# Fox/mLSTM decay tiles: gate sums for all token tiles batched into shared matmuls, with padded gate buffers, per-tile evacuation and a reordered pair schedule

A Trainium2 kernel in raw Bass, reviewed for correctness before it was run.

## The reference

~~~python
import jax, jax.numpy as jnp
from jax import lax
import numpy as np
D_MODEL = 1024
BATCH = 1
SEQ = 512
DEPTH = 1
CHUNK = 64
Q_BLOCK = 128
FOX_HEADS = D_MODEL // 128
FOX_HD = 64
FOX_W = FOX_HEADS * FOX_HD
ML_HEADS = 4
ML_HD = D_MODEL // 8
ML_W = ML_HEADS * ML_HD
CONV_K = 4
N_MEM = 256
X_HEADS = 4
X_HD = D_MODEL // X_HEADS
D_FF = 4 * D_MODEL
N_BRANCH = 2
EPS = 1e-6
SPLIT_SIZES = (FOX_W, FOX_W, FOX_W, FOX_HEADS,
               2 * ML_W, ML_W, ML_W, ML_HEADS, ML_HEADS,
               N_BRANCH * D_MODEL)
IN_WIDTH = sum(SPLIT_SIZES)
SPLIT_POINTS = tuple(int(s) for s in np.cumsum(SPLIT_SIZES)[:-1])
kernel_name = "hybrid_fox_mlstm_gated_trunk"
def rms_norm(x, g):
    xf = x.astype(jnp.float32)
    y = xf * lax.rsqrt(jnp.mean(xf * xf, axis=-1, keepdims=True) + EPS)
    return (y * g.astype(jnp.float32)).astype(x.dtype)
def causal_conv(u, w, b):
    S = u.shape[1]
    up = jnp.pad(u, ((0, 0), (CONV_K - 1, 0), (0, 0)))
    out = b
    for j in range(CONV_K):
        out = out + w[j] * up[:, j:j + S]
    return out
def fox_attention(q, k, v, fpre):
    B, S, H, d = q.shape
    nq = S // Q_BLOCK
    f32 = jnp.float32
    qf = q.astype(f32).transpose(0, 2, 1, 3) * (d ** -0.5)
    kf = k.astype(f32).transpose(0, 2, 1, 3)
    vf = v.astype(f32).transpose(0, 2, 1, 3)
    c = jnp.cumsum(jax.nn.log_sigmoid(fpre.astype(f32)), axis=1).transpose(0, 2, 1)
    qb = qf.reshape(B, H, nq, Q_BLOCK, d).transpose(2, 0, 1, 3, 4)
    cb = c.reshape(B, H, nq, Q_BLOCK).transpose(2, 0, 1, 3)
    kpos = jnp.arange(S)
    def block(args):
        qi, ci, i = args
        qpos = i * Q_BLOCK + jnp.arange(Q_BLOCK)
        logits = jnp.einsum('bhqd,bhkd->bhqk', qi, kf) + ci[..., :, None] - c[..., None, :]
        logits = jnp.where(kpos[None, :] <= qpos[:, None], logits, -jnp.inf)
        p = jax.nn.softmax(logits, axis=-1)
        return jnp.einsum('bhqk,bhkd->bhqd', p, vf)
    o = lax.map(block, (qb, cb, jnp.arange(nq)))
    return o.transpose(1, 0, 3, 2, 4).reshape(B, S, H * d)
def mlstm_chunkwise(q, k, v, ipre, fpre):
    B, S, H, d = q.shape
    L = CHUNK
    nc = S // L
    f32 = jnp.float32
    def chunked(t):
        return t.astype(f32).transpose(0, 2, 1, 3).reshape(B, H, nc, L, d)
    qc, kc, vc = chunked(q), chunked(k) * (d ** -0.5), chunked(v)
    ig = ipre.astype(f32).transpose(0, 2, 1).reshape(B, H, nc, L)
    logf = jax.nn.log_sigmoid(fpre.astype(f32)).transpose(0, 2, 1).reshape(B, H, nc, L)
    bcum = jnp.cumsum(logf, axis=-1)
    bL = bcum[..., -1]
    a = bL[..., None] - bcum + ig
    m_loc = jnp.max(a, axis=-1)
    wloc = jnp.exp(a - m_loc[..., None])
    C_loc = jnp.einsum('bhcl,bhcld,bhcle->bhcde', wloc, kc, vc)
    n_loc = jnp.einsum('bhcl,bhcld->bhcd', wloc, kc)
    def step(carry, xs):
        C, n, m = carry
        bl, ml, Cl, nl = xs
        m_new = jnp.maximum(bl + m, ml)
        s_old = jnp.exp(bl + m - m_new)
        s_loc = jnp.exp(ml - m_new)
        C_new = s_old[..., None, None] * C + s_loc[..., None, None] * Cl
        n_new = s_old[..., None] * n + s_loc[..., None] * nl
        return (C_new, n_new, m_new), (C, n, m)
    init = (jnp.zeros((B, H, d, d), f32), jnp.zeros((B, H, d), f32), jnp.zeros((B, H), f32))
    xs = (jnp.moveaxis(bL, 2, 0), jnp.moveaxis(m_loc, 2, 0),
          jnp.moveaxis(C_loc, 2, 0), jnp.moveaxis(n_loc, 2, 0))
    _, (C_prev, n_prev, m_prev) = lax.scan(step, init, xs)
    C_prev = jnp.moveaxis(C_prev, 0, 2)
    n_prev = jnp.moveaxis(n_prev, 0, 2)
    m_prev = jnp.moveaxis(m_prev, 0, 2)
    tri = jnp.tril(jnp.ones((L, L), dtype=bool))
    Dlog = bcum[..., :, None] - bcum[..., None, :] + ig[..., None, :]
    Dlog = jnp.where(tri, Dlog, -jnp.inf)
    inter_log = bcum + m_prev[..., None]
    m_t = jnp.maximum(inter_log, jnp.max(Dlog, axis=-1))
    Dw = jnp.exp(Dlog - m_t[..., None])
    inter_w = jnp.exp(inter_log - m_t)
    sqk = jnp.einsum('bhcld,bhcsd->bhcls', qc, kc) * Dw
    num = inter_w[..., None] * jnp.einsum('bhcld,bhcde->bhcle', qc, C_prev) \
        + jnp.einsum('bhcls,bhcse->bhcle', sqk, vc)
    den = inter_w * jnp.einsum('bhcld,bhcd->bhcl', qc, n_prev) + jnp.sum(sqk, axis=-1)
    h = num / jnp.maximum(jnp.abs(den), jnp.exp(-m_t))[..., None]
    return h.reshape(B, H, S, d).transpose(0, 2, 1, 3)
def cross_attention(hn, memn, wq, wkv, wo):
    B, S, _ = hn.shape
    q = (hn @ wq).reshape(B, S, X_HEADS, X_HD)
    kv = memn @ wkv
    k, v = jnp.split(kv, 2, axis=-1)
    k = k.reshape(B, -1, X_HEADS, X_HD)
    v = v.reshape(B, -1, X_HEADS, X_HD)
    logits = jnp.einsum('bqhd,bkhd->bhqk', q, k).astype(jnp.float32) * (X_HD ** -0.5)
    p = jax.nn.softmax(logits, axis=-1).astype(v.dtype)
    o = jnp.einsum('bhqk,bkhd->bqhd', p, v).reshape(B, S, D_MODEL)
    return o @ wo
def setup_inputs(seed: int = 0) -> dict:
    key = jax.random.key(seed)
    ks = jax.random.split(key, 32)
    f32 = jnp.float32
    def nrm(k, shape, fan_in):
        return jax.random.normal(k, shape, f32) * (fan_in ** -0.5)
    def gain(k, shape):
        return 1.0 + 0.02 * jax.random.normal(k, shape, f32)
    return {
        "x": jax.random.normal(ks[0], (BATCH, SEQ, D_MODEL), f32),
        "mem": jax.random.normal(ks[1], (BATCH, N_MEM, D_MODEL), f32),
        "norm_mix": gain(ks[2], (DEPTH, D_MODEL)),
        "norm_xattn": gain(ks[3], (DEPTH, D_MODEL)),
        "norm_mem": gain(ks[4], (DEPTH, D_MODEL)),
        "norm_mlp": gain(ks[5], (DEPTH, D_MODEL)),
        "w_in": nrm(ks[6], (DEPTH, D_MODEL, IN_WIDTH), D_MODEL),
        "b_fox_f": jax.random.uniform(ks[7], (DEPTH, FOX_HEADS), f32, 2.0, 5.0),
        "b_mlstm_i": 0.1 * jax.random.normal(ks[8], (DEPTH, ML_HEADS), f32),
        "b_mlstm_f": jax.random.uniform(ks[9], (DEPTH, ML_HEADS), f32, 3.0, 6.0),
        "b_gate": 0.01 * jax.random.normal(ks[10], (DEPTH, N_BRANCH * D_MODEL), f32),
        "conv_w": nrm(ks[11], (DEPTH, CONV_K, 2 * ML_W), CONV_K),
        "conv_b": 0.01 * jax.random.normal(ks[12], (DEPTH, 2 * ML_W), f32),
        "mlstm_norm": gain(ks[13], (DEPTH, ML_W)),
        "w_up_fox": nrm(ks[14], (DEPTH, FOX_W, D_MODEL), FOX_W),
        "w_up_mlstm": nrm(ks[15], (DEPTH, ML_W, D_MODEL), ML_W),
        "w_mix_out": nrm(ks[16], (DEPTH, D_MODEL, D_MODEL), D_MODEL),
        "w_xq": nrm(ks[17], (DEPTH, D_MODEL, D_MODEL), D_MODEL),
        "w_xkv": nrm(ks[18], (DEPTH, D_MODEL, 2 * D_MODEL), D_MODEL),
        "w_xo": nrm(ks[19], (DEPTH, D_MODEL, D_MODEL), D_MODEL),
        "w_mlp_in": nrm(ks[20], (DEPTH, D_MODEL, D_FF), D_MODEL),
        "w_mlp_out": nrm(ks[21], (DEPTH, D_FF, D_MODEL), D_FF),
        "norm_final": gain(ks[22], (D_MODEL,)),
    }
def reference(x, mem, norm_mix, norm_xattn, norm_mem, norm_mlp, w_in, b_fox_f, b_mlstm_i,
              b_mlstm_f, b_gate, conv_w, conv_b, mlstm_norm, w_up_fox, w_up_mlstm, w_mix_out,
              w_xq, w_xkv, w_xo, w_mlp_in, w_mlp_out, norm_final):
    B, S, _ = x.shape
    h = x
    for l in range(DEPTH):
        xn = rms_norm(h, norm_mix[l])
        proj = xn @ w_in[l]
        fq, fk, fv, ff, mqk, mv, mo, mi, mf, gpre = jnp.split(proj, SPLIT_POINTS, axis=-1)
        y_fox = fox_attention(fq.reshape(B, S, FOX_HEADS, FOX_HD),
                              fk.reshape(B, S, FOX_HEADS, FOX_HD),
                              fv.reshape(B, S, FOX_HEADS, FOX_HD),
                              ff + b_fox_f[l]).astype(h.dtype)
        qk = jax.nn.silu(causal_conv(mqk, conv_w[l], conv_b[l]))
        mq, mk = jnp.split(qk, 2, axis=-1)
        hm = mlstm_chunkwise(mq.reshape(B, S, ML_HEADS, ML_HD),
                             mk.reshape(B, S, ML_HEADS, ML_HD),
                             mv.reshape(B, S, ML_HEADS, ML_HD),
                             mi + b_mlstm_i[l], mf + b_mlstm_f[l])
        hm = hm * lax.rsqrt(jnp.mean(hm * hm, axis=-1, keepdims=True) + EPS)
        hm = hm.reshape(B, S, ML_W) * mlstm_norm[l].astype(jnp.float32)
        y_ml = (hm * jax.nn.sigmoid(mo.astype(jnp.float32))).astype(h.dtype)
        g = jax.nn.sigmoid(gpre + b_gate[l])
        g_fox, g_ml = jnp.split(g, 2, axis=-1)
        merged = g_fox * (y_fox @ w_up_fox[l]) + g_ml * (y_ml @ w_up_mlstm[l])
        h = h + merged @ w_mix_out[l]
        hn = rms_norm(h, norm_xattn[l])
        memn = rms_norm(mem, norm_mem[l])
        h = h + cross_attention(hn, memn, w_xq[l], w_xkv[l], w_xo[l])
        hn = rms_norm(h, norm_mlp[l])
        a = jax.nn.relu(hn @ w_mlp_in[l])
        h = h + (a * a) @ w_mlp_out[l]
    return rms_norm(h, norm_final)
_drawn_inputs = setup_inputs
def setup_inputs(seed=0):
    import zlib
    import numpy as np
    out = dict(_drawn_inputs(seed))
    spreads = {}
    factors = {'norm_mix': 4.647,
     'norm_xattn': 8.0,
     'norm_mem': 8.0,
     'norm_mlp': 9.179,
     'b_mlstm_i': 64.0,
     'b_gate': 8.0,
     'conv_b': 24.327,
     'mlstm_norm': 8.0,
     'norm_final': 22.46}
    for name, (base, spread) in spreads.items():
        noise = np.random.default_rng([zlib.crc32(name.encode()), seed]).standard_normal(out[name].shape)
        drawn = base * np.exp(spread * noise) if base else spread * noise
        out[name] = __import__('jax').numpy.asarray(drawn.astype(out[name].dtype))
    for name, factor in factors.items():
        out[name] = (out[name] * factor).astype(out[name].dtype)
    return out
~~~

## The kernel before

This version passed the check below.

Parts that the change does not touch are left out, as marked.

~~~python
from contextlib import ExitStack
import concourse.bass as bass
from concourse import mybir
F32 = mybir.dt.float32
F32R = mybir.dt.float32r
BF16 = mybir.dt.bfloat16
I32 = mybir.dt.int32
ALU = mybir.AluOpType
ACT = mybir.ActivationFunctionType
AX_X = mybir.AxisListType.X
P = 128
TOK = 512
NT = TOK // P
DM = 1024
KT = DM // P
FF = 4 * DM
MEM = 256
FOX_HEADS, FOX_HD = 8, 64
ML_HEADS, ML_HD = 4, 128
X_HEADS, X_HD = 4, 256
HALF_W = 512
CONV_K = 4
EPS = 1e-6
SEED = float(0x5F3759DF - 2 ** 30 - 2 ** 22)
HIDE = -1e30
C_FQ, C_FK, C_FV, C_FF = 0, 512, 1024, 1536
C_MQ, C_MK, C_MV, C_MO, C_MI, C_GF, C_GM = 1544, 2056, 2568, 3080, 3592, 3600, 4624
RING = 12
EDGE = 256
LOT = 4
STAGES = 3
WARM_UP = (6, 9)
LAST = FF // DM - 1
PRODUCTS = 7
PRODUCT = ((0, 0), (1, 0), (2, 0), (4, 2), (3, 1), (5, 3), (6, 0))
SUMMED = {1: (1, 0), 4: (2, 1), 2: (2, 0), 6: (3, 0)}
PAIRS = FOX_HEADS // 2
N_FOX = PAIRS * NT
N_ML = ML_HEADS * NT
N_X = X_HEADS * NT
X0 = N_ML
KB = 1024
ALIGN = 512
def make_units():
    u = [
        ("fox_v", "w_in", 0, KT, C_FV, NT),
        ("fox_q", "w_in", 0, KT, C_FQ, 4),
        ("fox_k", "w_in", 0, KT, C_FK, 4),
        ("conv_q", "w_in", 0, KT, C_MQ, 4),
        ("conv_k", "w_in", 0, KT, C_MK, 4),
        ("ml_v", "w_in", 0, KT, C_MV, NT),
        ("ml_o", "w_in", 0, KT, C_MO, 4),
        ("gate_fox0", "w_in", 0, KT, C_GF, 4),
        ("gate_ml0", "w_in", 0, KT, C_GM, 4),
# ... lines 55 to 83 left out
UNITS = make_units()
UNIT = {u[0]: n for n, u in enumerate(UNITS)}
# ... lines 86 to 108 left out
HALVES = make_halves()
HALF_AT = {h[:3]: i for i, h in enumerate(HALVES)}
FIRST_HALF = {h[0]: i for i, h in reversed(list(enumerate(HALVES)))}
# ... lines 112 to 154 left out
LOTS, LOT_OF, FREED, SUM_NO = make_lots()
LOADS = [sum(1 for x in LOTS[:i + 1] if x[3] == LOTS[i][3]) for i in range(len(LOTS))]
# ... lines 157 to 164 left out
def make_steps():
    steps = []
    at = {}
    def before(h, *what):
        at.setdefault(h, ([], []))[0].extend(what)
    def after(h, *what):
# ... lines 171 to 174 left out
              ("split_weights", 2), ("norm", 1), ("split_weights", 3), ("norm_root", 1), ("norm_scale", 1)]
    after(1, ("norm_turn", 1), ("norm_split", 1), ("norm", 2))
    after(2, ("norm_turn", 2), ("norm_split", 2), ("norm", 3))
    after(4, ("norm_turn", 3), ("norm_split", 3), ("split_weights", 4), ("split_weights", 5))
    before(first("fox_q") + 2, ("parameters", 0))
    before(first("fox_q") + 4, ("gates", 0))
    after(first("fox_q") + 4, ("gate_rows", 0))
    before(first("fox_k") - 2, ("gate_turn", 0))
    before(first("conv_q") - 4, ("decay", 0))
    h0 = first("conv_q") - 1
    pair_at = [h0 + 2 * t for t in range(N_FOX)]
    for t in range(N_FOX):
        before(pair_at[t] + 4, ("pair_turn", t))
    for t in range(N_FOX):
        before(pair_at[t] + 6, ("pair_values", t))
    for t in range(N_FOX):
        before(pair_at[t], ("pair_scores", t))
        after(pair_at[t], ("pair_exp", t))
        after(pair_at[t] + 1, ("pair_norm", t))
    for t in range(N_FOX):
        after(pair_at[t] + 4, ("pair_turned", t))
    place = [pair_at[-1] + 6 + t for t in range(X0)]
    for t in range(X0):
        before(place[t] + 4, ("values", t))
    for t in range(X0):
        before(place[t] + 2, ("turn", t))
    for t in range(X0):
# ... lines 202 to 319 left out
def trunk(nc, x, mem, norm_mix, norm_xattn, norm_mem, norm_mlp, w_in, b_fox_f, b_mlstm_i, b_mlstm_f,
# ... lines 321 to 325 left out
    with ExitStack() as ctx:
        def sem(name):
            return ctx.enter_context(nc.semaphore(name))
        def sb(name, shape, dt=F32):
            return ctx.enter_context(nc.sbuf_tensor(name, shape, dt))
# ... lines 331 to 335 left out
        pick_row = sb("pick_row", [P, 16])
        n_param = CONV_K * KT + KT + 2 * KT + ML_HEADS
        param_rows = sb("param_rows", [n_param, P])
        param = sb("param", [P, n_param])
        conv_taps = param[:, 0:CONV_K * KT].rearrange("p (j c) -> p c j", j=CONV_K)
        conv_bias = param[:, CONV_K * KT:CONV_K * KT + KT]
        gate_bias = param[:, CONV_K * KT + KT:CONV_K * KT + 3 * KT]
        ml_gain = param[:, CONV_K * KT + 3 * KT:n_param]
        bias16 = sb("bias16", [P, 16])
        gate16 = sb("gate16", [P, NT, 16])
        w16_both = sb("w16_both", [P, KT, 48], F32R)
        soft16 = sb("soft16", [P, 3, NT, rows])
        forget = sb("forget", [P, NT, rows])
        enter = sb("enter", [P, NT, rows])
        c_tile = sb("c_tile", [P, NT, rows])
        c_all = sb("c_all", [P, NT, rows])
        stat = sb("stat", [P, 2, 8])
        first_sum, first_mean = sb("first_sum", [P, NT]), sb("first_mean", [P, NT])
        second_sum = sb("second_sum", [P, 1])
        gain_rows = sb("gain_rows", [KT, P])
        gain_col = sb("gain_col", [P, KT])
        first_bias = sb("first_bias", [P, NT])
        eps = sb("eps", [P, 1])
        peak = sb("peak", [P, 2])
        total = sb("total", [P, 2])
        pair_total = sb("pair_total", [P, 2, 2])
# ... lines 362 to 387 left out
        conv_th = at("conv_th", 66.25, [P, 2, TOK])
        gate_rows = at("gate_rows", 66.25, [48, TOK])
        gate_m = at("gate_m", 58, [P, 4, TOK])
        ml_h = at("ml_h", 66.25, [P, ML_HD * NT])
        ml_h2 = at("ml_h2", 68.25, [P, ML_HD * NT])
        gate_f = at("gate_f", 70.5, [P, KT, TOK])
        ml_th = at("ml_th", 86.5, [P, 4, TOK])
        w16 = at("w16", 94.5, [P, KT, 16])
        upto = at("upto", 86.5, [P, P])
        beyond = at("beyond", 87, [P, P])
        minus1 = at("minus1", 87.5, [P, P])
        ones = at("ones", 88, [P, P])
        x_tok = at("x_tok", 24, [P, NT, DM])
        scaled = at("scaled", 72, [P, 2, DM])
        row_a = at("row_a", 80, [P, DM])
        row_b = at("row_b", 92, [P, DM])
        act2_hi, act2_lo = at("act2_hi", 0, [P, KT, TOK], F32R), at("act2_lo", 16, [P, KT, TOK], F32R)
        mem_k = at("mem_k", 32, [P, KT, MEM])
        h_tok = at("h_tok", 40, [P, NT, DM])
        mem_hi, mem_lo = at("mem_hi", 56, [P, KT, MEM], F32R), at("mem_lo", 64, [P, KT, MEM], F32R)
        mem_v = at("mem_v", 84, [P, MEM // P, DM])
        mem_tok = at("mem_tok", 86.5, [P, MEM // P, DM])
        x_prob = at("x_prob", 72, [P, 2, MEM])
        x_q = at("x_q", A1, [P, KT, TOK])
        x_prob_t = at("x_prob_t", A1 + 16, [P, X_HEADS, MEM // P, TOK])
# ... lines 413 to 419 left out
        two = [ctx.enter_context(nc.psum_tensor(f"bank{2 * i}", [P, 2, 512], F32)) for i in range(4)]
# ... lines 421 to 432 left out
        s_high = sem("s_high")
        s_low = sem("s_low")
        s_wsum = sem("s_wsum")
        s_fold, s_combined = sem("s_fold"), sem("s_combined")
        s_half = sem("s_half")
        s_taken = [sem("s_taken0"), sem("s_taken1")]
        s_squares, s_scaled, s_nturn = sem("s_squares"), sem("s_scaled"), sem("s_nturn")
        s_nhigh, s_nlow = sem("s_nhigh"), sem("s_nlow")
        s_w16 = sem("s_w16")
        s_grows, s_gturn = sem("s_grows"), sem("s_gturn")
        s_gate = sem("s_gate")
        s_gabs, s_gexp, s_gln, s_forget = sem("s_gabs"), sem("s_gexp"), sem("s_gln"), sem("s_forget")
        s_rows, s_dhigh, s_dlow, s_sums = sem("s_rows"), sem("s_dhigh"), sem("s_dlow"), sem("s_sums")
        s_qhigh = sem("s_qhigh")
        s_fscore, s_fpeak, s_fexp, s_fprob = sem("s_fscore"), sem("s_fpeak"), sem("s_fexp"), sem("s_fprob")
        s_fturn, s_fpt, s_fvalue = sem("s_fturn"), sem("s_fpt"), sem("s_fvalue")
        s_score, s_peak, s_exp, s_prob = sem("s_score"), sem("s_peak"), sem("s_exp"), sem("s_prob")
        s_pturn, s_pt, s_value = sem("s_pturn"), sem("s_pt"), sem("s_value")
        s_yfh, s_yfl = sem("s_yfh"), sem("s_yfl")
        s_emt, s_hm = sem("s_emt"), sem("s_hm")
        s_numer = sem("s_numer")
        s_mturn, s_mgate, s_ymh, s_yml = sem("s_mturn"), sem("s_mgate"), sem("s_ymh"), sem("s_yml")
        s_conv_u = sem("s_conv_u")
        s_acc, s_tanh, s_silu = sem("s_acc"), sem("s_tanh"), sem("s_silu")
        s_merged, s_merh, s_merl = sem("s_merged"), sem("s_merh"), sem("s_merl")
# ... lines 458 to 481 left out
            return bank[6 + j % 2 if j in (2, 3) else g % 2]
        def stage_pair(pair):
            lot, e, _ = LOT_OF[pair]
            return stage[LOTS[lot][3]][:, 2 * e:2 * e + 2, :]
        def lot_landed(eng, lot):
            eng.wait_ge(s_lot[LOTS[lot][3]], 16 * LOADS[lot])
        def folds(r, q, m):
            return 2 * PRODUCTS * r + 2 * q + m + 1
        def x_bank(h, d):
            return bank[(6 if h < X_HEADS - 1 else 2) + d]
        def decay_at(i):
            return P * i * (i + 1) // 2
        n_norm = 3 * NT + 2
        def norm_source(n):
            if n < NT:
                return x_tok[:, n, :]
            if n < NT + 2:
                return mem_tok[:, n - NT, :]
            return h_tok[:, (n - NT - 2) % NT, :]
        def by_square_root(n):
            return n < NT or n >= 2 * NT + 2
        def seeds(n):
            return n + 1 if n < NT else n - NT - 1
        def norm_gains(n):
            return ((row_a, s_row_a, 1), (row_b, s_row_b, 1), (row_a, s_row_a, 2),
# ... lines 507 to 564 left out
        def _(pool):
            n = 0
            def fill(ins):
                nonlocal n
                ins.then_inc(s_const, 1)
# ... lines 570 to 574 left out
            fill(pool.affine_select(out=ident[:], in_=ident[:], compare_op=ALU.not_equal, fill=1.0, base=0,
                                    pattern=[[-1, P]], channel_multiplier=1))
            assert n == N_IDENT
            fill(pool.memset(ident_b[:], 0.0))
            fill(pool.memset(hide_b[:], 0.0))
            fill(pool.memset(upto[:], 1.0))
            fill(pool.memset(beyond[:], -1.0))
            fill(pool.memset(minus1[:], -1.0))
            fill(pool.memset(pick_row[:], 0.0))
            fill(pool.memset(decay[:].bitcast(F32), 0.0))
            fill(pool.memset(conv_u[:], 0.0))
            fill(pool.memset(enter[:], 0.0))
            fill(pool.memset(w16_both[:].bitcast(F32), 0.0))
            pool.wait_ge(s_const, n)
            fill(pool.affine_select(out=ident_b[:], in_=ident_b[:], compare_op=ALU.not_equal, fill=1.0, base=0,
                                    pattern=[[-1, P]], channel_multiplier=1))
            fill(pool.affine_select(out=hide_b[:], in_=hide_b[:], compare_op=ALU.is_ge, fill=HIDE, base=0,
                                    pattern=[[-1, P]], channel_multiplier=1))
            fill(pool.affine_select(out=upto[:], in_=upto[:], compare_op=ALU.is_ge, fill=0.0, base=0,
                                    pattern=[[1, P]], channel_multiplier=-1))
            fill(pool.affine_select(out=beyond[:], in_=beyond[:], compare_op=ALU.is_gt, fill=0.0, base=0,
                                    pattern=[[-1, P]], channel_multiplier=1))
            for r in (0, 32, 64, 96):
                pool.wait_ge(s_const, n)
                fill(pool.affine_select(out=pick_row[:], in_=pick_row[:], compare_op=ALU.not_equal, fill=1.0,
# ... lines 600 to 604 left out
            def small(dst, src):
                nonlocal n_small
                with nc.allow_non_contiguous_dma(reason="small parameters"):
                    pool.dma_start(dst, src, allow_slow_non_contiguous=True).then_inc(s_small, 16)
                n_small += 1
            pool.wait_ge(s_xt[NT - 1], 16)
# ... lines 611 to 632 left out
        def _(act):
            def copy(dst, src, **k):
                return act.activation(dst, src, ACT.Copy, **k)
            def high_weights(pair):
# ... lines 637 to 646 left out
                if gain_of(pair, 0) is None:
                    copy(w_hi[:, r:r + 2, :], stage_pair(pair)).then_inc(s_high, 1)
                    return
                if pair == 0:
# ... lines 651 to 654 left out
            def take(g):
# ... lines 656 to 663 left out
                elif k == "fox_k":
                    copy(fk_hi[:, j, :], b[:]).then_inc(s_qhigh, 1)
                elif k == "fox_v":
                    copy(fox_v[:, j, :], b[:]).then_inc(free, 1)
                elif k == "ml_v":
                    copy(ml_v[:, j, :], b[:]).then_inc(free, 1)
                elif k in ("conv_q", "conv_k"):
                    c = j + (4 if k == "conv_k" else 0)
                    if c == 0:
                        act.wait_ge(s_const, N_CONST)
                    if c >= 2:
                        act.wait_ge(s_acc, c - 1)
                    copy(conv_u[:, c % 2, 3:3 + TOK], b[:]).then_inc(s_conv_u, 1)
                    if c >= 2:
                        act.wait_ge(s_silu, c - 1)
# ... lines 679 to 693 left out
                elif k == "mem_k":
                    copy(mem_k[:, 4 * order(n) + j, :], b[:, 0:MEM]).then_inc(free, 1)
                elif k == "x_q":
                    act.activation(x_q[:, 4 * order(n) + j, :], b[:], ACT.Copy, scale=X_HD ** -0.5).then_inc(free, 1)
                elif k == "mem_v":
                    copy(mem_v[:, j, HALF_W * order(n):HALF_W * (order(n) + 1)], b[:]).then_inc(free, 1)
                elif k == "mlp_in":
                    a = 4 * order(n) + j
# ... lines 702 to 706 left out
                    toks = slice(0, TOK // 2 if t % 2 == 0 and a < KT * LAST else TOK)
                    copy(act2_hi[:, t, toks], ff[:, t, toks]).then_inc(s_ah, 1)
            def norm(n):
                if n < NT:
# ... lines 711 to 764 left out
            for step, n in steps:
# ... lines 766 to 786 left out
                elif step == "act_sums":
                    u = n % 4
                    act.wait_ge(s_asum, 3 * n + 1)
                    copy(act2_hi[:, 2 * u, TOK // 2:TOK], ff[:, 2 * u + 1, TOK // 2:TOK]).then_inc(s_sh, 1)
                    act.wait_ge(s_asum, 3 * n + 2)
                    copy(sa_hi[:, u, :], ff[:, 2 * u, :]).then_inc(s_sh, 1)
                    act.wait_ge(s_asum, 3 * n + 3)
                    copy(sb_hi[:, u, :], ff[:, 2 * u + 1, 0:TOK // 2]).then_inc(s_sh, 1)
                elif step == "conv_tanh":
                    act.wait_ge(s_acc, n + 1)
                    act.activation(conv_th[:, n % 2, :], conv_acc[:, n % 2, :], ACT.Tanh).then_inc(s_tanh, 1)
                elif step == "gate_rows":
                    act.wait_ge(s_gate, 1)
                    copy(gate_rows[:], bank[6][0:48, :]).then_inc(s_grows, 1)
                elif step == "gate_turn":
                    act.wait_ge(s_gabs, 1)
                    act.activation(soft16[:, 1], soft16[:, 0], ACT.Exp, scale=-1.0).then_inc(s_gexp, 1)
                    act.wait_ge(s_gexp, 1)
                    act.activation(soft16[:, 2], soft16[:, 1], ACT.Ln, bias=1.0).then_inc(s_gln, 1)
                elif step == "decay":
                    for i in range(NT):
                        act.wait_ge(s_rows, i + 1)
                        copy(decay[0:rows, decay_at(i):decay_at(i + 1)], bank[2 + i][0:rows, 0:P * (i + 1)])\
                            .then_inc(s_dhigh, 1)
                elif step == "pair_exp":
                    keys = P * (n % NT + 1)
                    act.wait_ge(s_fpeak, n + 1)
                    if n >= 2:
                        act.wait_ge(s_fturn, n - 1)
                    for d in range(2):
                        act.activation((prob, prob_b)[n % 2][:, d, 0:keys], bank[2 + d][:, 0:keys], ACT.Exp,
                                       bias=peak[:, d:d + 1],
                                       accum_out=pair_total[:, n % 2, d:d + 1]).then_inc(s_fexp, 1)
                elif step == "pair_turned":
                    keys = P * (n % NT + 1)
                    act.wait_ge(s_fturn, n + 1)
                    if n >= 1:
                        act.wait_ge(s_fvalue, n)
                    copy(prob_t[:, :, 0:keys], two[2][:, :, 0:keys]).then_inc(s_fpt, 1)
                elif step == "probs" and n < X0:
                    _, _, keys = task(n)
# ... lines 828 to 839 left out
                elif step == "turned" and n < X0:
# ... lines 841 to 844 left out
                    else:
                        act.wait_ge(s_fvalue, N_FOX)
                    copy(prob_t[:, n % 2, 0:keys], bank[4][:, 0:keys]).then_inc(s_pt, 1)
                elif step == "turned":
                    h, i = (n - X0) // NT, n % NT
# ... lines 850 to 852 left out
                elif step == "fox_split":
                    act.wait_ge(s_fvalue, NT * (n + 1))
                    copy(yf_hi[:, n, :], bank[6 + n % 2][:]).then_inc(s_yfh, 1)
                elif step == "ml_quotient":
                    act.wait_ge(s_prob, NT * (n + 1))
# ... lines 858 to 868 left out
                elif step == "x_split":
                    for d in range(2):
                        act.wait_ge(s_xv, 2 * n + d + 1)
                        copy(act2_hi[:, 2 * n + d, :], x_bank(n, d)[:]).then_inc(s_oh, 1)
        @block.vector
        def _(dve):
            links = [0]
            def link(ins):
                links[0] += 1
                ins.then_inc(s_chain, 1)
                dve.wait_ge(s_chain, links[0])
            def inverse_root(dst, half, tmp):
                link(dve.tensor_scalar(dst.bitcast(I32), half.bitcast(I32), -0.5, SEED, ALU.mult, ALU.add))
                for trip in range(3):
# ... lines 883 to 887 left out
                    link(dve.scalar_tensor_tensor(dst, tmp, 1.5, dst, ALU.add, ALU.mult))
            def root_of(n, dst, half, tmp, done=None):
                dve.wait_ge(s_seed, seeds(n))
                link(dve.reciprocal(dst, stat[:, n % 2, 5:6]))
# ... lines 892 to 900 left out
            def low_weights(pair):
                dve.wait_ge(s_high, pair + 1)
                r = (2 * pair) % RING
                if gain_of(pair, 0) is None:
                    dve.tensor_tensor(w_lo[:, r:r + 2, :], stage_pair(pair), w_hi[:, r:r + 2, :].bitcast(F32),
                                      ALU.subtract).then_inc(s_low, 1)
                    return
                for d in range(2):
# ... lines 909 to 911 left out
            def weight_sum(pair):
# ... lines 913 to 923 left out
                dve.tensor_tensor(dst, stage[LOTS[plus][3]][:, rows, :], stage[LOTS[minus][3]][:, rows, :],
                                  ALU.subtract).then_inc(s_wsum, 1)
            def quarter(h, c):
                return h_tok[:, 2 * h:2 * h + 2, HALF_W * c:HALF_W * (c + 1)]
            def fold(i):
# ... lines 929 to 939 left out
                else:
                    dve.tensor_tensor(dst, src, dst, ALU.add).then_inc(s_fold, 1)
            def combine(t):
                dst, more = ((quarter(0, 0), p1), (p6[:], p1), (quarter(0, 1), p6), (quarter(0, 1), p5), (p7[:], p6),
# ... lines 944 to 946 left out
                else:
                    dve.wait_ge(s_combined, t)
                dve.tensor_tensor(dst, dst, more[:], ALU.add).then_inc(s_combined, 1)
            def act_sums(v):
                u, half = v % 4, TOK // 2
                a11, a21 = ff[:, 2 * u, 0:half], ff[:, 2 * u, half:TOK]
                a12, a22 = ff[:, 2 * u + 1, 0:half], ff[:, 2 * u + 1, half:TOK]
                dve.wait_ge(s_al, 2 * v + 2)
                dve.tensor_tensor(a22, a21, a22, ALU.add).then_inc(s_asum, 1)
                dve.tensor_tensor(a21, a11, a21, ALU.subtract)
                dve.wait_ge(s_asum, 3 * v + 1)
                dve.tensor_tensor(a11, a22, a11, ALU.subtract).then_inc(s_asum, 1)
                dve.wait_ge(s_asum, 3 * v + 2)
                dve.tensor_tensor(a12, a12, a11, ALU.subtract).then_inc(s_asum, 1)
# ... lines 961 to 968 left out
            def take(g):
# ... lines 970 to 1006 left out
                elif k in ("mix", "x_out", "mlp_last"):
# ... lines 1008 to 1015 left out
                    if g == GROUP0[-1] - 1:
                        dst = h_tok[:, j, HALF_W + EDGE:DM]
                        dve.tensor_tensor(dst, bank[2][:, EDGE:HALF_W], dst, ALU.add).then_inc(free, 1)
                        return
                    dst = h_tok[:, j, HALF_W * c:HALF_W * (c + 1)]
                    dve.tensor_tensor(dst, b[:], dst, ALU.add).then_inc(free, 1)
                elif k == "mlp_in":
                    a = 4 * order(n) + j
# ... lines 1024 to 1026 left out
                    dve.tensor_tensor(act2_lo[:, t, toks], ff[:, t, toks], act2_hi[:, t, toks].bitcast(F32),
                                      ALU.subtract).then_inc(s_al, 1)
            def silu(c):
                dst = ml_q[:, c, :] if c < 4 else ml_k[:, c - 4, :]
# ... lines 1031 to 1060 left out
            def take_first(g):
                dve.wait_ge(s_half, len(HALVES) - 2)
                dst = h_tok[:, NT - 1, HALF_W:HALF_W + EDGE]
                dve.tensor_tensor(dst, bank[g % 2][:, 0:EDGE], dst, ALU.add).then_inc(s_edge, 1)
            def norm_second(n):
                i = NT - 1
# ... lines 1067 to 1087 left out
            for step, n in steps:
# ... lines 1089 to 1110 left out
                elif step == "norm_split":
                    for b in range(2):
                        hi, lo = norm_target(n, b)
                        dve.wait_ge(s_nhigh, 2 * n + b + 1)
                        src = bank[2 + 2 * (n % 2) + b][:].rearrange("p (k t) -> p k t", k=4)
                        dve.tensor_tensor(lo, src, hi.bitcast(F32), ALU.subtract).then_inc(s_nlow, 1)
                elif step == "parameters":
                    dve.wait_ge(s_pturned, 1)
                    dve.tensor_scalar(param[:], bank[6][:, 0:n_param], 0.5, None, ALU.mult).then_inc(s_prep, 1)
                    dve.wait_ge(s_small, 16 * N_SMALL)
                    dve.wait_ge(s_const, N_CONST)
                    w16_hi, w16_lo = w16_both[:, :, 0:16], w16_both[:, :, 32:48]
                    link(dve.tensor_tensor(w16[:], w16[:], gain_col[:].unsqueeze(2).to_broadcast([P, KT, 16]), ALU.mult))
                    link(dve.tensor_copy(w16_hi, w16[:]))
                    dve.tensor_tensor(w16_lo, w16[:], w16_hi.bitcast(F32), ALU.subtract).then_inc(s_w16, 1)
                elif step == "conv_silu":
                    silu(n)
                elif step == "gate_turn":
                    dve.wait_ge(s_gturn, 1)
                    b16 = bias16[:].unsqueeze(1).to_broadcast([P, NT, 16])
                    link(dve.tensor_tensor(gate16[:], bank[7][:, 0:16 * NT].rearrange("p (i g) -> p i g", g=16),
                                           b16, ALU.add))
                    f = gate16[:, :, 0:rows]
                    dve.scalar_tensor_tensor(soft16[:, 0], f, -1.0, f, ALU.mult, ALU.max).then_inc(s_gabs, 1)
                    dve.wait_ge(s_gln, 1)
                    link(dve.tensor_scalar(soft16[:, 1], f, -1.0, 0.0, ALU.mult, ALU.max))
                    link(dve.tensor_tensor(forget[:], soft16[:, 1], soft16[:, 2], ALU.add))
                    dve.wait_ge(s_const, N_CONST)
                    dve.tensor_copy(enter[:, :, FOX_HEADS:rows], gate16[:, :, rows:16]).then_inc(s_forget, 1)
                elif step == "decay":
                    for i in range(NT):
                        dve.wait_ge(s_dhigh, i + 1)
                        dve.tensor_tensor(decay[32:32 + rows, decay_at(i):decay_at(i + 1)],
                                          bank[2 + i][0:rows, 0:P * (i + 1)],
                                          decay[0:rows, decay_at(i):decay_at(i + 1)].bitcast(F32),
                                          ALU.subtract).then_inc(s_dlow, 1)
                    dve.wait_ge(s_dlow, NT)
                    dve.tensor_copy(decay[64:P, :], decay[0:64, :].bitcast(F32)).then_inc(s_dlow, 1)
                    dve.wait_ge(s_sums, 1)
                    link(dve.tensor_scalar(c_tile[:], bank[6][:, 0:NT * rows].rearrange("p (i g) -> p i g", i=NT),
                                           -1.0, None, ALU.mult))
                    link(dve.tensor_scalar(c_all[:], bank[6][:, 64:64 + NT * rows].rearrange("p (i g) -> p i g", i=NT),
                                           -1.0, None, ALU.mult))
                elif step == "pair_exp":
                    dve.wait_ge(s_fscore, n + 1)
                    dve.tensor_reduce(peak[:], two[1][:, :, 0:P * (n % NT + 1)], AX_X, ALU.max, negate=True)\
                       .then_inc(s_fpeak, 1)
                elif step == "pair_norm":
                    keys = P * (n % NT + 1)
                    dve.wait_ge(s_fexp, 2 * (n + 1))
                    link(dve.reciprocal(inv[:], pair_total[:, n % 2]))
                    for d in range(2):
                        p = (prob, prob_b)[n % 2][:, d, 0:keys]
                        dve.tensor_scalar(p, p, inv[:, d:d + 1], None, ALU.mult).then_inc(s_fprob, 1)
                elif step == "probs" and n >= X0:
                    i2 = n % 2
# ... lines 1167 to 1171 left out
                    p = x_prob[:, i2, :]
                    dve.tensor_scalar(p, p, inv[:, i2:i2 + 1], None, ALU.mult).then_inc(s_prob, 1)
                elif step == "probs":
                    h, i, keys = task(n)
# ... lines 1176 to 1180 left out
                    dve.tensor_tensor(ml_m[:, i2, 1:2], c_tile[:, i, row:row + 1], ml_top[:, h, i:i + 1],
                                      ALU.subtract).then_inc(s_peak, 1)
                    dve.wait_ge(s_exp, n + 1)
                    if n >= 2:
# ... lines 1185 to 1216 left out
                elif step == "ml_split":
# ... lines 1218 to 1221 left out
                    dve.scalar_tensor_tensor(ym_lo[:, n, :], ml_h2[:], ml_gain[:, n:n + 1],
                                             ym_hi[:, n, :].bitcast(F32), ALU.mult, ALU.subtract).then_inc(s_yml, 1)
                elif step == "merge_split":
                    dve.wait_ge(s_merh, n + 1)
                    dve.scalar_tensor_tensor(act1_lo[:, n, :], gate_f[:, n, :], 0.5, act1_hi[:, n, :].bitcast(F32),
                                             ALU.mult, ALU.subtract).then_inc(s_merl, 1)
                elif step == "x_split":
                    for d in range(2):
                        dve.wait_ge(s_oh, 2 * n + d + 1)
                        dve.tensor_tensor(act2_lo[:, 2 * n + d, :], x_bank(n, d)[:],
                                          act2_hi[:, 2 * n + d, :].bitcast(F32), ALU.subtract).then_inc(s_ol, 1)
        @block.tensor
        def _(pe):
# ... lines 1235 to 1327 left out
            def gates():
                pe.wait_ge(s_const, N_CONST)
                pe.wait_ge(s_w16, 1)
                pe.wait_ge(s_nlow, 2 * NT)
                pe.wait_ge(s_prep, 1)
                for k in range(KT):
                    if k == KT - 1:
                        pe.matmul(bank[6][0:16, :], w16_both[:, k, 0:16], act1_lo[:, k, :], start=False, stop=False)
                    ins = pe.matmul(bank[6][0:48, :], w16_both[:, k, :], act1_hi[:, k, :], start=(k == 0),
                                    stop=(k == KT - 1))
                    if k < KT - 1:
                        pe.matmul(bank[6][0:16, :], w16_both[:, k, 0:16], act1_lo[:, k, :], start=False, stop=False)
                ins.then_inc(s_gate, 1)
            def decays():
                pe.wait_ge(s_forget, 1)
                for i in range(NT):
                    for j in range(i + 1):
                        dst = bank[2 + i][0:rows, P * j:P * j + P]
                        pe.matmul(dst, enter[:, j, :], ident[:], start=True, stop=False)
                        for u in range(j, max(i, j + 1)):
                            m = upto if j == i else beyond if u == j else minus1
                            ins = pe.matmul(dst, forget[:, u, :], m[:], start=False, stop=(u == max(i, j + 1) - 1))
                    ins.then_inc(s_rows, 1)
                for i in range(NT):
                    pe.matmul(bank[6][:, rows * i:rows * i + rows], upto[:], forget[:, i, :], start=True, stop=True)
                for i in range(NT):
                    for u in range(i + 1):
                        ins = pe.matmul(bank[6][:, 64 + rows * i:64 + rows * i + rows],
                                        (upto if u == i else ones)[:], forget[:, u, :],
                                        start=(u == 0), stop=(u == i))
                ins.then_inc(s_sums, 1)
            def pair_scores(t):
                p, i = t // NT, t % NT
                keys, tok = P * (i + 1), slice(P * i, P * i + P)
                cols = slice(decay_at(i), decay_at(i) + keys)
                if t == 0:
                    pe.wait_ge(s_dlow, NT + 1)
                if i == 0:
                    taken(pe, GROUP0[UNIT["fox_k"]] + p)
                if t >= 1:
                    pe.wait_ge(s_fexp, 2 * t)
                for q in range(4):
                    for d in range(2):
                        r = slice(FOX_HD * d, FOX_HD * d + FOX_HD)
                        still = pick[r, 2 * p + d:2 * p + d + 1].to_broadcast([FOX_HD, P]) if q == 3 else (fq_hi, fq_hi, fq_lo)[q][r, p, tok]
                        moving = decay[r, cols] if q == 3 else (fk_hi, fk_lo, fk_hi)[q][r, p, 0:keys]
                        pe.matmul(bank[2 + d][:, 0:keys], still, moving, start=(q == 0), stop=False)
                for d in range(2):
                    ins = pe.matmul(bank[2 + d][:, P * i:keys], ident_b[:], hide_b[:], start=False, stop=True)
                ins.then_inc(s_fscore, 1)
            def pair_turn(t):
# ... lines 1379 to 1386 left out
                ins.then_inc(s_fturn, 1)
            def pair_values(t):
                p, i = t // NT, t % NT
                pe.wait_ge(s_fpt, t + 1)
# ... lines 1391 to 1402 left out
            def scores(t):
# ... lines 1404 to 1406 left out
                if t == 0:
                    pe.wait_ge(s_silu, KT)
                    pe.wait_ge(s_fpt, N_FOX)
                    pe.wait_ge(s_fexp, 2 * N_FOX)
                else:
                    pe.wait_ge(s_prob, t)
# ... lines 1413 to 1415 left out
                pe.matmul(s[:, 0:keys], pick[0:64, FOX_HEADS + h:FOX_HEADS + h + 1].to_broadcast([64, P]), decay[0:64, cols], start=True, stop=False)
                pe.matmul(s[:, P * i:keys], ident_b[:], hide_b[:], start=False, stop=True).then_inc(s_score, 1)
            def x_scores(t):
                h, i = (t - X0) // NT, t % NT
# ... lines 1420 to 1478 left out
            pe.wait_ge(s_const, N_IDENT)
            pe.transpose(bank[4][:, 0:KT], gain_rows[:], ident[0:KT, 0:KT]).then_inc(s_gains_turned, 1)
            for _ in range(WARM_UP[1]):
                pe.matmul(bank[7][:, 0:P], ones[:], ones[:], start=True, stop=True)
# ... lines 1483 to 1506 left out
                    pair_values(n)
                elif step == "scores":
                    x_scores(n) if n >= X0 else scores(n)
                elif step == "turn":
                    turn(n)
                elif step == "values":
                    values(n)
                elif step == "ml_turn":
                    ml_turn(n)
                elif step == "x_values":
                    x_values(n)
N_SMALL = 6
N_CONST = 22
N_IDENT = 3
_INS = ["x", "mem", "norm_mix", "norm_xattn", "norm_mem", "norm_mlp", "w_in", "b_fox_f", "b_mlstm_i",
        "b_mlstm_f", "b_gate", "conv_w", "conv_b", "mlstm_norm", "w_up_fox", "w_up_mlstm", "w_mix_out",
        "w_xq", "w_xkv", "w_xo", "w_mlp_in", "w_mlp_out", "norm_final"]
def kernel(**inputs):
    import numpy as np
    import concourse.bacc as bacc
    from concourse.bass_utils import run_bass_kernel_spmd
    nc = bacc.Bacc("TRN2", target_bir_lowering=False, num_devices=1)
    arrays, args = {}, []
    for name in _INS:
        a = np.ascontiguousarray(inputs[name])
# ... lines 1532 to 1534 left out
        args.append(nc.dram_tensor(f"in_{name}", a.shape, F32, kind="ExternalInput").ap())
    args.append(nc.dram_tensor("out_0", (TOK, DM), F32, kind="ExternalOutput").ap())
# ... lines 1537 to 1540 left out
~~~

## The change

The decay stage built each (query tile, key tile) block from its own short chain of fp32 matmuls with 12 output rows. The new version pads `forget` and `enter` to 32 rows per token tile, so one matmul serves all four tiles. Diagonal blocks land in bank 2, and blocks one tile back land in bank 3. VectorE derives the blocks two and three tiles back by adding a per-row constant (`late`). The cumulative sums are batched the same way, the wider gate buffers share space that is used only later, and `pair_values` is issued ahead of `pair_turn` within a half.

~~~diff
--- before.py
+++ after.py
@@ -38,8 +38,9 @@
 N_FOX = PAIRS * NT
 N_ML = ML_HEADS * NT
 N_X = X_HEADS * NT
 X0 = N_ML
+DECAY_TILES = [(i, j) for i in range(NT) for j in range(i)] + [(i, i) for i in range(NT)]
 KB = 1024
 ALIGN = 512
 def make_units():
     u = [
@@ -183,11 +184,11 @@
     before(first("conv_q") - 4, ("decay", 0))
     h0 = first("conv_q") - 1
     pair_at = [h0 + 2 * t for t in range(N_FOX)]
     for t in range(N_FOX):
+        before(pair_at[t] + 6, ("pair_values", t))
+    for t in range(N_FOX):
         before(pair_at[t] + 4, ("pair_turn", t))
-    for t in range(N_FOX):
-        before(pair_at[t] + 6, ("pair_values", t))
     for t in range(N_FOX):
         before(pair_at[t], ("pair_scores", t))
         after(pair_at[t], ("pair_exp", t))
         after(pair_at[t] + 1, ("pair_norm", t))
@@ -344,10 +345,9 @@
         bias16 = sb("bias16", [P, 16])
         gate16 = sb("gate16", [P, NT, 16])
         w16_both = sb("w16_both", [P, KT, 48], F32R)
         soft16 = sb("soft16", [P, 3, NT, rows])
-        forget = sb("forget", [P, NT, rows])
-        enter = sb("enter", [P, NT, rows])
+        late = sb("late", [P, 2])
         c_tile = sb("c_tile", [P, NT, rows])
         c_all = sb("c_all", [P, NT, rows])
         stat = sb("stat", [P, 2, 8])
         first_sum, first_mean = sb("first_sum", [P, NT]), sb("first_mean", [P, NT])
@@ -396,8 +396,10 @@
         upto = at("upto", 86.5, [P, P])
         beyond = at("beyond", 87, [P, P])
         minus1 = at("minus1", 87.5, [P, P])
         ones = at("ones", 88, [P, P])
+        forget = at("forget", 88.5, [P, NT + 2, 32])
+        enter = at("enter", 89.5, [P, NT, 32])
         x_tok = at("x_tok", 24, [P, NT, DM])
         scaled = at("scaled", 72, [P, 2, DM])
         row_a = at("row_a", 80, [P, DM])
         row_b = at("row_b", 92, [P, DM])
@@ -441,8 +443,9 @@
         s_w16 = sem("s_w16")
         s_grows, s_gturn = sem("s_grows"), sem("s_gturn")
         s_gate = sem("s_gate")
         s_gabs, s_gexp, s_gln, s_forget = sem("s_gabs"), sem("s_gexp"), sem("s_gln"), sem("s_forget")
+        s_late = sem("s_late")
         s_rows, s_dhigh, s_dlow, s_sums = sem("s_rows"), sem("s_dhigh"), sem("s_dlow"), sem("s_sums")
         s_qhigh = sem("s_qhigh")
         s_fscore, s_fpeak, s_fexp, s_fprob = sem("s_fscore"), sem("s_fpeak"), sem("s_fexp"), sem("s_fprob")
         s_fturn, s_fpt, s_fvalue = sem("s_fturn"), sem("s_fpt"), sem("s_fvalue")
@@ -490,8 +493,13 @@
         def x_bank(h, d):
             return bank[(6 if h < X_HEADS - 1 else 2) + d]
         def decay_at(i):
             return P * i * (i + 1) // 2
+        def decay_tile(i, j):
+            return decay[:, decay_at(i) + P * j:decay_at(i) + P * j + P]
+        def decay_sums(i, j):
+            r, q = (i, 0) if i == j else (j, i - 1 - j)
+            return bank[2 if i == j else 3][32 * r:32 * r + rows, P * q:P * q + P]
         n_norm = 3 * NT + 2
         def norm_source(n):
             if n < NT:
                 return x_tok[:, n, :]
@@ -583,8 +591,9 @@
             fill(pool.memset(pick_row[:], 0.0))
             fill(pool.memset(decay[:].bitcast(F32), 0.0))
             fill(pool.memset(conv_u[:], 0.0))
             fill(pool.memset(enter[:], 0.0))
+            fill(pool.memset(forget[:], 0.0))
             fill(pool.memset(w16_both[:].bitcast(F32), 0.0))
             pool.wait_ge(s_const, n)
             fill(pool.affine_select(out=ident_b[:], in_=ident_b[:], compare_op=ALU.not_equal, fill=1.0, base=0,
                                     pattern=[[-1, P]], channel_multiplier=1))
@@ -803,12 +812,14 @@
                     act.activation(soft16[:, 1], soft16[:, 0], ACT.Exp, scale=-1.0).then_inc(s_gexp, 1)
                     act.wait_ge(s_gexp, 1)
                     act.activation(soft16[:, 2], soft16[:, 1], ACT.Ln, bias=1.0).then_inc(s_gln, 1)
                 elif step == "decay":
-                    for i in range(NT):
-                        act.wait_ge(s_rows, i + 1)
-                        copy(decay[0:rows, decay_at(i):decay_at(i + 1)], bank[2 + i][0:rows, 0:P * (i + 1)])\
-                            .then_inc(s_dhigh, 1)
+                    for i, j in DECAY_TILES:
+                        if i == j:
+                            act.wait_ge(s_rows, 2)
+                        else:
+                            act.wait_ge(s_late, 2)
+                        copy(decay_tile(i, j)[0:rows, :], decay_sums(i, j)).then_inc(s_dhigh, 1)
                 elif step == "pair_exp":
                     keys = P * (n % NT + 1)
                     act.wait_ge(s_fpeak, n + 1)
                     if n >= 2:
@@ -1133,19 +1144,23 @@
                     f = gate16[:, :, 0:rows]
                     dve.scalar_tensor_tensor(soft16[:, 0], f, -1.0, f, ALU.mult, ALU.max).then_inc(s_gabs, 1)
                     dve.wait_ge(s_gln, 1)
                     link(dve.tensor_scalar(soft16[:, 1], f, -1.0, 0.0, ALU.mult, ALU.max))
-                    link(dve.tensor_tensor(forget[:], soft16[:, 1], soft16[:, 2], ALU.add))
                     dve.wait_ge(s_const, N_CONST)
+                    link(dve.tensor_tensor(forget[:, 0:NT, 0:rows], soft16[:, 1], soft16[:, 2], ALU.add))
                     dve.tensor_copy(enter[:, :, FOX_HEADS:rows], gate16[:, :, rows:16]).then_inc(s_forget, 1)
                 elif step == "decay":
-                    for i in range(NT):
-                        dve.wait_ge(s_dhigh, i + 1)
-                        dve.tensor_tensor(decay[32:32 + rows, decay_at(i):decay_at(i + 1)],
-                                          bank[2 + i][0:rows, 0:P * (i + 1)],
-                                          decay[0:rows, decay_at(i):decay_at(i + 1)].bitcast(F32),
-                                          ALU.subtract).then_inc(s_dlow, 1)
-                    dve.wait_ge(s_dlow, NT)
+                    dve.wait_ge(s_rows, 1)
+                    link(dve.tensor_copy(late[:], bank[4][:, 0:2]))
+                    dve.tensor_scalar(bank[3][0:64, P:2 * P], bank[3][0:64, 0:P], late[0:64, 0:1], None, ALU.add)\
+                       .then_inc(s_late, 1)
+                    dve.tensor_scalar(bank[3][0:32, 2 * P:3 * P], bank[3][0:32, 0:P], late[0:32, 1:2], None, ALU.add)\
+                       .then_inc(s_late, 1)
+                    for i, j in DECAY_TILES:
+                        dve.wait_ge(s_dhigh, len(DECAY_TILES) - (NT if i > j else 0))
+                        dve.tensor_tensor(decay_tile(i, j)[32:32 + rows, :], decay_sums(i, j),
+                                          decay_tile(i, j)[0:rows, :].bitcast(F32), ALU.subtract).then_inc(s_dlow, 1)
+                    dve.wait_ge(s_dlow, len(DECAY_TILES))
                     dve.tensor_copy(decay[64:P, :], decay[0:64, :].bitcast(F32)).then_inc(s_dlow, 1)
                     dve.wait_ge(s_sums, 1)
                     link(dve.tensor_scalar(c_tile[:], bank[6][:, 0:NT * rows].rearrange("p (i g) -> p i g", i=NT),
                                            -1.0, None, ALU.mult))
@@ -1339,30 +1354,29 @@
                         pe.matmul(bank[6][0:16, :], w16_both[:, k, 0:16], act1_lo[:, k, :], start=False, stop=False)
                 ins.then_inc(s_gate, 1)
             def decays():
                 pe.wait_ge(s_forget, 1)
-                for i in range(NT):
-                    for j in range(i + 1):
-                        dst = bank[2 + i][0:rows, P * j:P * j + P]
-                        pe.matmul(dst, enter[:, j, :], ident[:], start=True, stop=False)
-                        for u in range(j, max(i, j + 1)):
-                            m = upto if j == i else beyond if u == j else minus1
-                            ins = pe.matmul(dst, forget[:, u, :], m[:], start=False, stop=(u == max(i, j + 1) - 1))
+                gates_in = enter[:].rearrange("p i r -> p (i r)")
+                from_tile = [forget[:, u:u + NT, :].rearrange("p i r -> p (i r)") for u in range(3)]
+                for b, m in ((3, beyond), (2, upto)):
+                    dst = bank[b][:, 0:P]
+                    pe.matmul(dst, gates_in, ident[:], start=True, stop=False)
+                    ins = pe.matmul(dst, from_tile[0], m[:], start=False, stop=True)
+                    if b == 3:
+                        pe.matmul(bank[4][:, 0:2], from_tile[1], minus1[:, 0:2], start=True, stop=False)
+                        ins = pe.matmul(bank[4][:, 1:2], from_tile[2], minus1[:, 0:1], start=False, stop=True)
                     ins.then_inc(s_rows, 1)
-                for i in range(NT):
-                    pe.matmul(bank[6][:, rows * i:rows * i + rows], upto[:], forget[:, i, :], start=True, stop=True)
-                for i in range(NT):
-                    for u in range(i + 1):
-                        ins = pe.matmul(bank[6][:, 64 + rows * i:64 + rows * i + rows],
-                                        (upto if u == i else ones)[:], forget[:, u, :],
-                                        start=(u == 0), stop=(u == i))
+                pe.matmul(bank[6][:, 0:NT * rows], upto[:], forget[:, 0:NT, 0:rows], start=True, stop=True)
+                for u in range(NT):
+                    ins = pe.matmul(bank[6][:, 64 + rows * u:64 + NT * rows], (ones if u else upto)[:],
+                                    forget[:, 0:NT - u, 0:rows], start=(u == 0), stop=(u == NT - 1))
                 ins.then_inc(s_sums, 1)
             def pair_scores(t):
                 p, i = t // NT, t % NT
                 keys, tok = P * (i + 1), slice(P * i, P * i + P)
                 cols = slice(decay_at(i), decay_at(i) + keys)
                 if t == 0:
-                    pe.wait_ge(s_dlow, NT + 1)
+                    pe.wait_ge(s_dlow, len(DECAY_TILES) + 1)
                 if i == 0:
                     taken(pe, GROUP0[UNIT["fox_k"]] + p)
                 if t >= 1:
                     pe.wait_ge(s_fexp, 2 * t)
@@ -1515,9 +1529,9 @@
                     ml_turn(n)
                 elif step == "x_values":
                     x_values(n)
 N_SMALL = 6
-N_CONST = 22
+N_CONST = 23
 N_IDENT = 3
 _INS = ["x", "mem", "norm_mix", "norm_xattn", "norm_mem", "norm_mlp", "w_in", "b_fox_f", "b_mlstm_i",
         "b_mlstm_f", "b_gate", "conv_w", "conv_b", "mlstm_norm", "w_up_fox", "w_up_mlstm", "w_mix_out",
         "w_xq", "w_xkv", "w_xo", "w_mlp_in", "w_mlp_out", "norm_final"]
~~~

## The check

The check is the build for the chip, then a run in the instruction-level simulator with its race detector on. The run must end, and the outputs must be finite and agree with the reference within bounds. The ways it can end:

A. it passes
B. a data race: two accesses to the same memory (SBUF, PSUM or DRAM) that nothing orders, a PSUM bank conflict among them
C. a semaphore race: a wait that different increments can meet, or an increment or clear that is not ordered with a wait and can change what the wait sees
D. deadlock or hang: instructions wait on each other for ever, whether the build finds the cycle, the simulator stops, or the run times out
E. NaN or inf turns up in an output or on the way
F. wrong values: finite, but they differ from the reference by more than the check allows
G. a read of memory that was never written or still holds another tile's data, or an access out of bounds
H. the build refuses the kernel: no space, an operand or instruction that the hardware rules do not allow, or a check of the builder such as low-precision accumulation
I. the chip stops the program with an error

## The review, before the run

**Algebra.** The old chain was `enter_j`, then `upto` for i=j; otherwise `beyond` on tile j and `minus1` on tiles j+1..i-1.
- Slot 32j+r of `from_tile[u]` is tile j+u.
- Bank 4 column 0 is therefore -F(j+1), and column 1 is -(F(j+1)+F(j+2)).
- `bank[3][0:64, P:2 * P]` covers j=0,1, giving blocks (2,0) and (3,1). `bank[3][0:32, 2 * P:3 * P]` gives (3,0).
- `decay_sums` uses r=j, q=i-1-j, which matches. Diagonals are at `bank[2][32*i...]`.
- For `c_all`, block i receives `forget` tile i-u, with `upto` at u=0 and `ones` afterwards. This is the old sum.

**Accumulation flags.** In bank 4 the start matmul covers columns 0:2, and the second adds to column 1, whose bit is already set. No matmul that writes column 0 has `stop=True`, but the passing `pair_scores` leaves columns without a `stop=True` matmul of their own in the same way. In bank 6 the second group's start clears bits only, so columns 0:48 keep their data.

**Initialisation.** `from_tile[2]` reads tiles 2..5. Tiles 4 and 5 and rows 12..31 come from the new `memset(forget[:])`. That is one more fill, and `N_CONST` goes from 22 to 23. `dve.wait_ge(s_const, N_CONST)` now precedes the `forget` write, and PE waits for the same count in `gates()`.

**Semaphore counts.**
- `s_rows`: PE gives 2. DVE waits 1, by which time banks 3 and 4 are finished. ACT waits 2.
- `s_late`: DVE gives 2, and ACT waits 2 before any bank 3 read.
- `s_dhigh`: ACT gives 10, the six off-diagonal tiles first. DVE waits 10-4=6 for those, then 10.
- `s_dlow`: 10 plus the copy makes 11. PE waits `len(DECAY_TILES) + 1` = 11.

Each of these semaphores has a single incrementing engine in the shown code.

**Bank conflicts.**
- While DVE works in banks 4 and 3, PE is in bank 2 and then bank 6.
- ACT reads bank 3 only after both DVE writes, and DVE returns to it only after six ACT copies.
- ACT then reads bank 2 while DVE reads bank 3. DVE enters bank 2 only at `s_dhigh` 10.
- `pair_scores(0)` reuses banks 2 and 3 after `s_dlow` 11.
- Bank 4 is next written by `pair_turn(0)`, after the linked read into `late`.
- Bank 6 is reused by `pair_values(0)`, behind a chain through `s_fpt` that includes the DVE reads for `c_all`.

**Same-engine hazards.** `late` is written under `link`. The two PSUM adds write disjoint columns and read only 0:P. The copy into `decay[64:P]` waits for all ten low parts.

**Shared space.** `forget` takes 88.5–89.25 KB and `enter` 89.5–90 KB. Both lie inside the second row of `ml_th` (88.5–90.5). The first row already covers `upto` through `ones`, whose last PE reader is the same final matmul that reads `forget`. The ordering that protected `ones` should therefore protect these too. `mem_tok` and `mem_v` overlap the same constants and come later. This place deserves the least trust, because some placements are not shown.

**Reordered schedule.** At one half PE now runs `pair_values(t-1)` and then `pair_turn(t)`. The former waits `s_fpt` >= t, which comes from a `pair_turned` two halves earlier. Nothing waits forward. ACT's new wait on `s_late` depends only on DVE work that needs earlier ACT steps, so no cycle forms.

**Operand rules.** Partition starts are 0, 32, 64 and 96. The low-part subtraction mixes PSUM at 32r with SBUF at 0. The Trainium skill's VectorE page applies the start-partition rule to SBUF inputs, and there is one here. PSUM writes are fp32. The moving operand `forget[:, 0:NT, 0:rows]` is 3-D against a 48-column output; element counts agree, leaving a small builder risk.

**Numerics.** The far blocks get the same fp32 terms, with one addition moved to VectorE. This is harmless.

Chances: A 0.84, B 0.05, C 0.01, D 0.02, E 0.01, F 0.02, G 0.01, H 0.04, I 0.00.

Forecast: A.

## The result

The version passed the check. It also gave the right result on a Trainium2 chip.

## An earlier try

An earlier version of this change failed with a data race:

~~~text
PsumBankConflict: PSUM bank conflict (core 0): DVE READ(bank2) and the earlier Activation READ(bank2) both use PSUM bank 3, partitions 0-31, and nothing orders them: the earlier instruction is Activation instruction #63 and engine DVE is only synchronized with Activation instructions through #60. Two engines may not access one 2048-byte PSUM bank within the same 32-partition quadrant at the same time, reads included and whether or not their bytes overlap (here partitions 0-11 on Activation and 0-11 on DVE): the bank is one single-ported RAM per partition and the hardware does not arbitrate. On trn2 the NEFF runs to completion and NRT reports TRAINIUM_NC_ERROR_TYPE_PSUM_COLLISION (NRT_EXEC_COMPLETED_WITH_ERR, code 1004), a colliding read can return corrupted data and a colliding Activation or DVE write is mostly dropped; measured for every pairing of a PE write, an Activation read or write and a DVE read or write in one block, clean across quadrants and across banks. Order the two with a semaphore wait, or put them on different banks. (neuron-cc's scheduler fences such pairs, in a pass concourse does not run; Tile serializes the accesses to each PSUM bank.)
[cut]
~~~

From that version to this one:

~~~diff
--- before.py
+++ after.py
@@ -1149,20 +1149,20 @@
                     link(dve.tensor_tensor(forget[:, 0:NT, 0:rows], soft16[:, 1], soft16[:, 2], ALU.add))
                     dve.tensor_copy(enter[:, :, FOX_HEADS:rows], gate16[:, :, rows:16]).then_inc(s_forget, 1)
                 elif step == "decay":
                     dve.wait_ge(s_rows, 1)
                     link(dve.tensor_copy(late[:], bank[4][:, 0:2]))
                     dve.tensor_scalar(bank[3][0:64, P:2 * P], bank[3][0:64, 0:P], late[0:64, 0:1], None, ALU.add)\
                        .then_inc(s_late, 1)
                     dve.tensor_scalar(bank[3][0:32, 2 * P:3 * P], bank[3][0:32, 0:P], late[0:32, 1:2], None, ALU.add)\
                        .then_inc(s_late, 1)
-                    for n_tile, (i, j) in enumerate(DECAY_TILES):
-                        dve.wait_ge(s_dhigh, n_tile + 1)
+                    for i, j in DECAY_TILES:
+                        dve.wait_ge(s_dhigh, len(DECAY_TILES) - (NT if i > j else 0))
                         dve.tensor_tensor(decay_tile(i, j)[32:32 + rows, :], decay_sums(i, j),
                                           decay_tile(i, j)[0:rows, :].bitcast(F32), ALU.subtract).then_inc(s_dlow, 1)
                     dve.wait_ge(s_dlow, len(DECAY_TILES))
                     dve.tensor_copy(decay[64:P, :], decay[0:64, :].bitcast(F32)).then_inc(s_dlow, 1)
                     dve.wait_ge(s_sums, 1)
                     link(dve.tensor_scalar(c_tile[:], bank[6][:, 0:NT * rows].rearrange("p (i g) -> p i g", i=NT),
                                            -1.0, None, ALU.mult))
                     link(dve.tensor_scalar(c_all[:], bank[6][:, 64:64 + NT * rows].rearrange("p (i g) -> p i g", i=NT),
                                            -1.0, None, ALU.mult))
~~~

## Which parts matter

Each of these was run through the same check:

- the change without its part at lines 587 to 810 (from `fill(pool.memset(w16_both[:].bitcast(F32), 0.0))`) of the kernel before: was refused by the build ("AssertionError:  /   line 1548, in kernel: trunk(nc, *args) /   line 572, in trunk: @block.gpsimd")
- the change without its part at lines 1137 to 1357 (from `link(dve.tensor_tensor(forget[:], soft16[:, 1], soft16[:, 2], ALU.add)`) of the kernel before: was refused by the build ("AssertionError: tensor_tensor free size mismatch: AP[0] has 192 elements per partition, AP[1] has 48 elements per partition /   line 1548, in kernel: trunk(nc, *args) /   line 884, in trunk: @block.vector")
- the change without its part at lines 1364 to 1519 (from `pe.wait_ge(s_dlow, NT + 1)`) of the kernel before: was refused by the build ("AssertionError:  /   line 1551, in kernel: trunk(nc, *args) /   line 572, in trunk: @block.gpsimd")

## Why

The riskiest place is bank 3. ScalarE copies six off-diagonal blocks out of it, and VectorE reads the same blocks again for the low parts.

With rows = 12, `decay_sums` puts (1,0), (2,0) and (3,0) in partitions 0-11 of bank 3, and (2,1) and (3,1) in partitions 32-43. ScalarE and VectorE must therefore not be in the same quadrant of that bank together, even on different columns.

`DECAY_TILES` lists the six off-diagonal tiles first, and ScalarE increments `s_dhigh` once per tile. In `dve.wait_ge(s_dhigh, len(DECAY_TILES) - (NT if i > j else 0))`, off-diagonal tiles wait for 10 - 4 = 6. That count means every ScalarE read of bank 3 in the decay step is finished. ScalarE may then be in bank 2 while VectorE is in bank 3, and VectorE enters bank 2 only at 10.

The earlier try decides this point. It waited `dve.wait_ge(s_dhigh, n_tile + 1)`, which ordered each VectorE read after the copies up to the same tile and not after later ones. ScalarE could go on to another tile in the same quadrant. The detector reported two reads in "PSUM bank 3, partitions 0-31, and nothing orders them". The two versions differ only in the loop header and that wait. The message does not say which trips collided.

By the code the four diagonal tiles lie in four different quadrants of bank 2. The full wait of 10 is more than the quadrant rule needs there. A per-tile wait for the diagonals alone was not run.

The other orderings rest on the code:

- **Bank 4.** The increment of `s_rows` for b = 3 sits on the last bank 4 matmul, so `dve.wait_ge(s_rows, 1)` covers banks 3 and 4. An increment on the bank 3 matmul would let VectorE read bank 4 into `late` too early (not run).
- **VectorE writes in bank 3.** ScalarE does `act.wait_ge(s_late, 2)`. A wait of 1 would leave its reads of quadrant 0 unordered against the second add (not run).
- **Reuse of banks 2 and 3.** `s_dlow` gets ten low parts and one copy, and PE waits for `len(DECAY_TILES) + 1` = 11.

The values hold because slot 32j + r of `from_tile[u]` is tile j + u. Columns 0 and 1 of `late` are -F(j+1) and -(F(j+1) + F(j+2)). Added to the one-back block, they give (2,0), (3,1) and (3,0).

In bank 4 the second matmul has `start=False`, so column 1 accumulates. On the chip, with `start=True` it would keep only -F(j+2) (not run). `c_all` block i receives tile i - u at each u up to i, which is the old sum.

Tiles 4 and 5 and the padding rows are zeroed by `fill(pool.memset(forget[:], 0.0))`. The runs with a part left out show only bookkeeping. Two runs, the first and the last listed, separate that fill from `N_CONST = 23`, and each stops on an assertion in the `@block.gpsimd` section. By their line ranges each also undoes another edit: the ScalarE decay copies in one, the wait on `s_dlow` in the other. The count of fills is the likely cause, but the assertion line is not printed. The remaining run, second in the list, stops on sizes, 192 against 48, because the padded `forget` meets the old unsliced add.

The runs do not isolate the new placement of `forget` and `enter` under `ml_th`, or the swap of `pair_values` and `pair_turn`. That both are safe is shown only by the whole version passing.

## On a chip

The version also gave the right result on a Trainium2 chip, but how many runs that covers is not stated. The Trainium skill's PSUM page says a collision depends on two engines meeting in one bank and quadrant and that nothing arbitrates, so the protection here is the semaphore order in the code and not a clean run.

## The review in hindsight

The forecast was right. The deciding step was in the bank section: "ACT reads bank 3 only after both DVE writes, and DVE returns to it only after six ACT copies." Together with the count "DVE waits 10-4=6 for those, then 10", it closes exactly the race that the earlier try had.

For bank conflicts the review checked by bank, without relying on disjoint columns or on the fact that both sides only read.

One statement is looser than the code. The review says of `upto` through `ones` that their "last PE reader is the same final matmul that reads `forget`". In the printed code that holds for `ones` and `forget`. `upto` is last read at u = 0 of that loop, and `beyond` and `minus1` earlier still. The conclusion survives, since those readers come earlier. The safety of the shared space was argued by analogy with `ones`, and the review named it as the place of least trust.

## What to carry to other kernels

When blocks that were spread over several PSUM banks are packed into fewer, recheck every pair of engines that accesses them. A semaphore count that was enough before may no longer keep two readers out of the same bank and 32-partition quadrant, and reads by two engines count as a conflict. For a wait on a total count, check that the producer's order puts its accesses to that bank before the count is reached, and that something else orders any later ones; read the tile list together with the wait.
